# A change to a kernel

A Trainium2 kernel in raw Bass. Each change is traced through the code before it is run; then its result is given, and at the end why.

## The inputs

From the reference program:

~~~python
D_MODEL = 1024
BATCH = 1
SEQ = 512
DEPTH = 1
N_HEADS = 8
QK_NOPE_DIM = 64
QK_ROPE_DIM = 32
V_HEAD_DIM = 64
Q_LORA_RANK = 256
KV_LORA_RANK = 128
ATTN_WIDTH = N_HEADS * V_HEAD_DIM
CONV_WIDTH = 512
CONV_K = 3
N_BRANCH = 2
BRANCH_WIDTH = 512
D_FF = 2816
N_SUB = 3
ROPE_THETA = 10000.0
Q_BLOCK = 128
EPS = 1e-6
IN_COLS = Q_LORA_RANK + KV_LORA_RANK + QK_ROPE_DIM + 3 * CONV_WIDTH + N_BRANCH * D_MODEL
GRID_W = 64
CTX_LEN = 256
D_FOURIER = 256
FOURIER_GROUPS = 4
D_CONV = 256
CONV_WIDTH_2 = 31
N_NA_HEADS = 8
NA_HEAD_DIM = 64
D_NA = N_NA_HEADS * NA_HEAD_DIM
WIN_ROWS = 8
WIN_COLS = 16
QKV_START = D_FOURIER + 2 * D_CONV
KV_START = QKV_START + D_NA
D_IN = QKV_START + 3 * D_NA
D_MIX = D_FOURIER + D_CONV + D_NA
D_FF_2 = 4 * D_MODEL
N_MOD = 6
RMS_EPS = 1e-6
LN_EPS = 1e-5
_drawn_inputs = setup_inputs
def setup_inputs(seed=0):
    out = dict(first_inputs(seed))
    for name, value in second_inputs(seed + 1).items():
        if name != "x":
            out[name + "_2"] = value
    return out
def setup_inputs(seed=0):
    import zlib
    import numpy as np
    out = dict(_drawn_inputs(seed))
    spreads = {}
    factors = {'b_ada': 2.979,
     'q_a_norm': 8.0,
     'kv_a_norm': 8.0,
     'q_norm_nope': 8.0,
     'k_norm_nope': 8.0,
     'q_norm_rope': 8.0,
     'k_norm_rope': 8.0,
     'norm1_g_2': 4.511,
     'conv_dw_b_2': 30.781,
     'conv_norm_g_2': 20.909,
     'conv_norm_b_2': 49.707,
     'conv_pw_b_2': 44.007,
     'na_rpb_2': 8.0,
     'norm2_g_2': 3.664}
    for name, (base, spread) in spreads.items():
        noise = np.random.default_rng([zlib.crc32(name.encode()), seed]).standard_normal(out[name].shape)
        drawn = base * np.exp(spread * noise) if base else spread * noise
        out[name] = __import__('jax').numpy.asarray(drawn.astype(out[name].dtype))
    for name, factor in factors.items():
        out[name] = (out[name] * factor).astype(out[name].dtype)
    return out
~~~

## The kernel

This version passes the check below. Parts that the changes do not touch are left out, as marked.

~~~python
import numpy as np
import concourse.bass as bass
from concourse import mybir
from contextlib import ExitStack, contextmanager
F32 = mybir.dt.float32
F32R = mybir.dt.float32r
I32 = mybir.dt.int32
ALU = mybir.AluOpType
ACT = mybir.ActivationFunctionType
AX = mybir.AxisListType
P = 128
D = 1024
KC = D // P
# ... lines 14 to 20 left out
DQ = DN + DR
# ... lines 22 to 42 left out
STRIP = KC * P
GEM = 256
GEM_RING = 4
FOLD = GEM // 32
FFN_PARTS = [(0, 8), (8, 8), (16, 6)]
FFN_STRIPS = sum(2 * n + KC for _, n in FFN_PARTS)
# ... lines 49 to 52 left out
U_BRANCH = U_GATE + 16
# ... lines 54 to 58 left out
U_MLP = U_OUT2 + KC
MLP_PARTS = 4
STRIPS = U_MLP + MLP_PARTS * 2 * KC
# ... lines 62 to 66 left out
class Tally:
    def __init__(self, sem):
        self.sem, self.n, self.it, self.per, self.start = sem, 0, None, 0, 0
    def enter(self, it, per):
        self.it, self.per, self.start = it, per, self.n
    def leave(self, times):
        assert self.n == self.start + self.per, (self.sem, self.n, self.start, self.per)
        self.n, self.it = self.start + self.per * times, None
    def add(self, k=1):
        self.n += k
        return self.n if self.it is None else self.it * self.per + self.n
@contextmanager
def loop(eng, times, *tallies):
# ... lines 80 to 82 left out
    with eng.Fori(0, times) as it:
        for t, per in tallies:
            t.enter(it, per)
        yield it
        for t, per in tallies:
            t.leave(times)
def block_pair_kernel(nc, a, out):
    with ExitStack() as ctx:
        place = [(nc.sbuf_base + 63) // 64 * 64]
        def sb(name, shape, dt=F32, over=None):
            size = int(np.prod(shape[1:])) * 4
            offset = place[0] if over is None else over
            if over is None:
# ... lines 96 to 120 left out
        GHALF = sb("GHALF", [P, 3 * KC])
# ... lines 122 to 135 left out
        GBUF = sb("GBUF", [P, GEM_RING * KC * GEM], over=scratch)
        GACC = sb("GACC", [P, 2 * GEM], over=scratch + GEM_RING * KC * GEM * 4)
# ... lines 138 to 219 left out
        gem_in = [sem(f"gem_in{i}") for i in range(GEM_RING)]
        gem_done = sem("gem_done")
# ... lines 222 to 336 left out
        def strip_of(t, slot):
            return t[:, slot * STRIP:(slot + 1) * STRIP]
# ... lines 339 to 347 left out
        def gem_ffn0(seq):
            return lambda it, g: it * GEM_RING + (seq + g)
        def gem_up1(part):
            def tile(it, g):
                return it * 2 + (T_ADA + g // 2 + (4 * part if g % 2 else 8 + 8 * part))
            return tile
        def gem_down1(part):
            return lambda it, g: T_ADA + 12 + 8 * part + g
        GEM_PLAN = [[(8, gem_ffn0(8), 4, gem_ffn0(16)), (8, gem_ffn0(20), 4, gem_ffn0(28)), (4, gem_ffn0(32), 0, None)],
                    [(8, gem_up1(0), 4, gem_down1(0)), (8, gem_up1(1), 4, gem_down1(1)), (0, None, 0, None)]]
        GEM_AFTER = (0, 2, 4, 6)
        def up_turn(ups, chunks):
            return 2 if not ups else GEM_RING if ups == chunks else chunks
        T_ADA = 9 * D // GEM
        T_2 = T_ADA + 6 * D // GEM
# ... lines 363 to 366 left out
        def _(sp):
            def load_strip(u, slot, src):
                dst = strip_of(RAW, slot)[:, 0:src.shape[1] * src.shape[2]]
                sp.wait_ge(lo_ready, u + 1)
                sp.dma_start(dst.rearrange("p (k n) -> p k n", k=src.shape[1]), src).then_inc(raw_in[slot], 16)
            def load_gem(slot, src):
                dst = GBUF[:, slot * KC * GEM:(slot + 1) * KC * GEM].rearrange("p (k n) -> p k n", k=KC)
                sp.dma_start(dst, src).then_inc(gem_in[slot], 16)
            def load_strips(u0, count, src):
                with loop(sp, count // RING) as it:
                    for j in range(RING):
                        load_strip(it * RING + (u0 + j), (u0 + j) % RING, src(it * RING + j))
            def load_gem_after(slot, seq, src):
                sp.wait_ge(gem_done, seq - (GEM_RING - 1))
                load_gem(slot, src)
            def load_ffn(u, f, seq, w13, w2, src):
                for part, (c0, chunks) in enumerate(FFN_PARTS):
                    ups, tile_up, downs, tile_down = GEM_PLAN[f][part]
                    per = up_turn(ups, chunks)
                    def turn(it, first=0):
                        for j in range(2 * per):
                            col = (it * per + (j // 2 + c0)) * P + (j % 2) * FF
                            if j >= first:
                                load_strip(it * 2 * per + (u + j), (u + j) % RING, w13[:, :, bass.ds(col, P)])
                            if ups and j % 2 and j // 2 < GEM_RING:
                                load_gem_after(j // 2, it * GEM_RING + (seq + j // 2), src(tile_up(it, j // 2)))
                    if u == U_FFN0:
                        turn(0, LEAD)
                        for it in range(1, chunks // per):
                            turn(it)
                    else:
                        with loop(sp, chunks // per) as it:
                            turn(it)
                    u, seq = u + 2 * chunks, seq + ups
                    for m in range(KC):
                        load_strip(u + m, (u + m) % RING, w2[:, c0:c0 + chunks, m * P:(m + 1) * P])
                        if downs and m in GEM_AFTER:
                            g = GEM_AFTER.index(m)
                            load_gem_after(g, seq + g, src(tile_down(0, g)))
                    u, seq = u + KC, seq + downs
            def rows(dst, names):
                at = 0
                for name in names:
# ... lines 410 to 412 left out
                    sp.dma_start(dst[at:at + n, :], flat.rearrange("(r p) -> r p", p=P)).then_inc(rows_in, 16)
                    at += n
            def ada(t):
                return w_ada[:, :, bass.ds(t * GEM, GEM)]
            def ada2(t):
                return ada_2[:, :, bass.ds((t - T_ADA) * GEM, GEM)]
# ... lines 419 to 422 left out
            for t in range(GEM_RING):
# ... lines 424 to 436 left out
            load_gem_after(0, GEM_RING, ada(GEM_RING))
# ... lines 438 to 446 left out
            at = 0
            for name, n in (("q_norm_nope", DN), ("k_norm_nope", DN), ("q_norm_rope", DR), ("k_norm_rope", DR)):
                sp.dma_start(HEADW[:, at:at + n], a[name].to_broadcast([P, n])).then_inc(head_in, 16)
                at += n
# ... lines 451 to 453 left out
            for part in (0, 2, 1):
                u = U_CONV + 4 * (0, 2, 1)[part]
                load_strips(u, 4, lambda m: w_in[:, :, i3 + part * CW + m * P:i3 + part * CW + (m + 1) * P])
                if part == 0:
# ... lines 458 to 466 left out
            load_ffn(U_FFN1, 1, T_ADA, w13[1], w2[1], ada2)
# ... lines 468 to 486 left out
            for part in range(MLP_PARTS):
                u = U_MLP + 2 * KC * part
                load_strips(u, KC, lambda m: w_mlp1[:, :, bass.ds(m * P + part * D, P)])
                load_strips(u + KC, KC, lambda m: w_mlp2[:, part * KC:(part + 1) * KC, bass.ds(m * P, P)])
# ... lines 491 to 539 left out
        def _(pe):
# ... lines 541 to 543 left out
            def products(dst, slot, blocks, hi, lo, n, cols=P, first=True, last=True):
                for i, (b, k) in enumerate(blocks):
                    w_hi = W_HI[:, slot * STRIP + b * cols:slot * STRIP + (b + 1) * cols]
                    w_lo = W_LO[:, slot * STRIP + b * cols:slot * STRIP + (b + 1) * cols]
# ... lines 548 to 552 left out
            def strip(u, slot, hi, lo, chunks=KC, n=S, cols=P, each=None):
                wait_strip(u)
                for k in range(chunks):
                    if each is not None:
                        pe.wait_ge(each[0], each[1] + k + 1)
                    mm = products(bank[slot][0:cols, 0:n], slot, [(k, k)], hi, lo, n, cols,
                                  first=k == 0, last=k == chunks - 1)
                mm.then_inc(strip_done, 1)
            def strips(u0, count, hi, lo, chunks=KC, n=S, each=None):
                with loop(pe, count // RING) as it:
                    for j in range(RING):
                        strip(it * RING + (u0 + j), (u0 + j) % RING, hi, lo, chunks, n, each=each if j == 0 else None)
            def first_strips(u0, hi, lo, each):
                for j in range(LEAD):
                    wait_strip(u0 + j)
                slots = [(u0 + j) % RING for j in range(LEAD)]
                for k in range(KC):
                    at = [slice(s * STRIP + k * P, s * STRIP + (k + 1) * P) for s in slots]
                    pe.wait_ge(each[0], each[1] + k + 1)
                    for s, cut in zip(slots, at):
# ... lines 573 to 575 left out
                    for s, cut in zip(slots, at):
# ... lines 577 to 579 left out
            def new_strips(u0, count, hi, lo, each):
                first_strips(u0, hi, lo, each)
                strip(u0 + LEAD, (u0 + LEAD) % RING, hi, lo)
                strips(u0 + RING, count - RING, hi, lo)
# ... lines 584 to 600 left out
            def fold(c0, c1, tiles):
                pe.wait_ge(gem_done, tiles)
# ... lines 603 to 608 left out
            def widened(chunks):
                return alo_ready, alo.add(chunks) - chunks
            def ffn(u, after_up, after_down):
                for i, (_, chunks) in enumerate(FFN_PARTS):
                    if i == 0:
                        new_strips(u, 2 * chunks, H_HI, H_LO, normed())
                    else:
                        strips(u, 2 * chunks, H_HI, H_LO)
                    u += 2 * chunks
                    after_up[i]()
                    strips(u, KC, A_HI, A_LO, chunks, each=widened(chunks))
# ... lines 620 to 650 left out
            def mixer1():
# ... lines 652 to 684 left out
                for n in range(2 * H):
                    if n >= 4:
                        pe.wait_ge((turn_act, turn_dve)[n % 2], n // 2 - 1)
                    for t in range(TT):
                        at = (t * H + n // 2) * DQ
                        mm = pe.transpose(bank[4 + n % 4][0:DQ, t * P:(t + 1) * P], (QTOK, KTOK)[n % 2][:, at:at + DQ], IDENT[:, :])
# ... lines 691 to 711 left out
                with loop(pe, KC // RING) as it:
                    for j in range(RING):
                        u = it * RING + (U_BRANCH + j)
                        slot = (U_BRANCH + j) % RING
                        wait_strip(u)
                        products(bank[slot][:, :], slot, [(k, k) for k in range(4)], A_HI, A_LO, S)
                        products(bank[4 + slot][:, :], slot, [(k, k) for k in range(4, KC)], A_HI, A_LO, S).then_inc(strip_done, 1)
                new_strips(U_OUT, KC, H_HI, H_LO, (mhi_ready, 0, mlo_ready, 0))
            def context():
                fold(M_CTX, M_COLS, T_2)
# ... lines 722 to 730 left out
            def mixer2():
# ... lines 732 to 775 left out
                def over_tokens(c):
                    for t in range(TT):
                        for i, table in enumerate((TCOS, TSIN)):
                            at = t * S + (2 * c + i) * P
                            mm = pe.matmul(bank[c][:, :], UC[:, at:at + P], chunk(table, t), start=t + i == 0, stop=t + i == TT)
# ... lines 781 to 826 left out
            def mlp():
                stat()
                spread()
                for part in range(MLP_PARTS):
                    u = U_MLP + 2 * KC * part
                    if part == 0:
# ... lines 833 to 835 left out
                    if part < MLP_PARTS - 1:
# ... lines 837 to 890 left out
            ffn(U_FFN1, [lambda: fold(64, M_2, T_ADA),
                         nothing, lambda: fold(M_2, M_CTX, T_2)], [nothing, context, nothing])
# ... lines 893 to 897 left out
        def _(act):
            def split_hi(u, slot, turn):
                act.wait_ge(raw_in[slot], turn * 16 + 16)
                act.wait_ge(strip_done, u + 1)
                act.activation(strip_of(W_HI, slot), strip_of(RAW, slot), ACT.Copy).then_inc(hi_ready, 1)
            def split_next(u0, it, j):
                u = u0 + j + LEAD
                if not isinstance(it, int) or it * RING + u < STRIPS:
                    split_hi(it * RING + u, u % RING, it + u // RING)
# ... lines 907 to 913 left out
            def norm(shift, between=None):
                for k in range(KC):
# ... lines 916 to 918 left out
                    if between is not None and k % 2:
                        between(k // 2)
            def ffn_up(u0, chunks):
                with loop(act, chunks // 2) as it:
                    for p in range(2):
                        split_next(u0, it, 2 * p)
                        split_next(u0, it, 2 * p + 1)
                        g = u0 + 2 * p
                        act.wait_ge(strip_done, it * RING + (g + 1 + RING))
                        act.activation(SG[:, p * S:(p + 1) * S], bank[g % RING][:, :], ACT.Silu).then_inc(silu_ready, 1)
                        act.wait_ge(bank_free, it * RING + (g + 2 + RING))
                        act.activation(chunk(A_HI, it * 2 + p), HF[:, p * S:(p + 1) * S], ACT.Copy).then_inc(ahi_ready, 1)
            def down(u0, squares):
                if squares:
                    for k in range(KC + 1):
                        if k < KC:
                            split_next(u0, 0, k)
                        if k:
                            act.wait_ge(bank_free, u0 + k + RING)
                            act.wait_ge(sq_used, squares + k - 2)
                            square(k - 1, (k - 1) % 2)
                    return
                with loop(act, KC // RING) as it:
                    for j in range(RING):
                        split_next(u0, it, j)
# ... lines 944 to 964 left out
            def mixer1():
                token_rms()
                norm(24)
                for j in range(4):
                    split_next(U_LATENT, 0, j)
# ... lines 970 to 973 left out
                for j in range(4):
                    split_next(U_CONV, 0, j)
# ... lines 976 to 978 left out
                with loop(act, 2) as it:
                    for j in range(4):
                        split_next(U_CONV + 4, it, j)
# ... lines 982 to 995 left out
                with loop(act, TT, (hsum, 1)) as t:
# ... lines 997 to 999 left out
                    for j in range(RING):
                        split_next(U_GATE, t, j)
# ... lines 1002 to 1019 left out
                with loop(act, KC // RING) as it:
                    for j in range(RING):
                        split_next(U_BRANCH, it, j)
                        act.wait_ge(merged, it * RING + (j + 1))
                        act.activation(chunk(H_HI, it * RING + j), UN[:, j % 2 * S:(j % 2 + 1) * S], ACT.Copy).then_inc(mhi_ready, 1)
                down(U_OUT, 2 * (KC - 1))
            def mixer2():
                act.wait_ge(gem_done, T_2)
                def context_strip(s):
                    split_next(U_CTX, 0, s)
# ... lines 1030 to 1040 left out
                for s in range(len(IN2_COLS)):
                    u = U_IN2 + s
                    split_next(U_IN2, 0, s)
# ... lines 1044 to 1051 left out
                    if s >= 6:
                        act.wait_ge(strip_done, u + 1 + RING)
                        part, c = (s - 6) // 4, (s - 6) % 4
                        if part == 0:
# ... lines 1056 to 1059 left out
                        elif part == 1:
# ... lines 1061 to 1098 left out
                down(U_OUT2, 4 * (KC - 1))
            def mlp():
                token_rms()
                norm(M_2 + 3 * KC)
                for part in range(MLP_PARTS):
                    u = U_MLP + 2 * KC * part
                    with loop(act, KC // RING) as it:
                        for j in range(RING):
                            split_next(u, it, j)
# ... lines 1108 to 1113 left out
                    down(u + KC, 5 * (KC - 1) if part == MLP_PARTS - 1 else 0)
# ... lines 1115 to 1125 left out
                act.wait_ge(cols_turned, i + 1)
                act.activation(dst, bank[b][:, 0:dst.shape[1]], ACT.Copy).then_inc(cols_ready, 1)
            act.sem_inc(bank_free, RING)
            for i in range(3):
                act.wait_ge(pe_gem_done, i + 1)
                act.activation(GROW[:, i * GEM:(i + 1) * GEM], bank[(6, 7, 5)[i]][0:1, 0:GEM], ACT.Copy).then_inc(grow_ready, 1)
            for u in range(LEAD):
                act.wait_ge(raw_in[u], 16)
                act.activation(strip_of(W_HI, u), strip_of(RAW, u), ACT.Copy).then_inc(hi_ready, 1)
            norm(0)
            u = U_FFN0
            for i, (_, chunks) in enumerate(FFN_PARTS):
                ffn_up(u, chunks)
                u += 2 * chunks
                down(u, KC - 1 if i == 2 else 0)
                u += KC
            mixer1()
            token_rms()
            norm(48)
            u = U_FFN1
            for i, (_, chunks) in enumerate(FFN_PARTS):
                ffn_up(u, chunks)
                u += 2 * chunks
                if i == 1:
                    act.wait_ge(ctx_in, 16)
                    for t in range(2):
                        act.activation(SQ[:, :], CTOK[:, t * D:(t + 1) * D], ACT.Square,
                                       accum_out=STAT[:, 200 + t:201 + t]).then_inc(ctx_sq, 1)
                        act.wait_ge(ctx_sq, t + 1)
                    act.activation(STAT[:, 200:202], STAT[:, 200:202], ACT.Sqrt, bias=CONST[:, 0:1],
                                   scale=1.0 / D).then_inc(ctx_std, 1)
                down(u, 3 * (KC - 1) if i == 2 else 0)
                u += KC
                if i == 1:
                    for k in range(KC):
                        act.wait_ge(ctx_full, k + 1)
                        act.activation(chunk(C_HI, k, CTX), chunk(HF, k % 4, CTX), ACT.Copy).then_inc(chi_ready, 1)
            mixer2()
            mlp()
            token_rms(TT - 1)
            act.wait_ge(y_scaled, 1)
            for t in range(TT):
                act.wait_ge(y_turned, t + 1)
                act.activation(YTOK[:, t * D:t * D + S], bank[4 + t][:, :], ACT.Copy,
                               scale=RMS[:, TT + t:TT + t + 1]).then_inc(ytok_act, 1)
        @block.vector
        def _(dve):
            seq = Tally(dve_seq)
            def after(ins):
                ins.then_inc(dve_seq, 1)
                dve.wait_ge(dve_seq, seq.add())
            def split_lo(u, slot):
                dve.wait_ge(hi_ready, u + 1)
                dve.tensor_tensor(strip_of(W_LO, slot), strip_of(RAW, slot), strip_of(W_HI, slot).bitcast(F32),
                                  ALU.subtract).then_inc(lo_ready, 1)
            def split_next(u0, it, j, per=RING):
                u = u0 + j + LEAD
                if not isinstance(it, int) or it * per + u < STRIPS:
                    split_lo(it * per + u, u % RING)
            silu, ahi, nhi, std = Tally(silu_ready), Tally(ahi_ready), Tally(nhi_ready), Tally(std_ready)
            hsq, hstd, rinv = Tally(head_sq), Tally(head_std), Tally(rinv_ready)
            gem_seq = KC + 2
            h_own, alo_own = Tally(h_ready), Tally(alo_ready)
            h_own.n = alo_own.n = 2
            gem_of = [Tally(gem_in[i]) for i in range(GEM_RING)]
            def gem_tile(slot, vec, at):
                g = GBUF[:, slot * KC * GEM:(slot + 1) * KC * GEM]
                acc = GACC[:, 0:GEM], GACC[:, GEM:]
                for k in range(KC):
                    if k < 2:
                        ins = dve.tensor_scalar(acc[k], g[:, k * GEM:(k + 1) * GEM], CSIL[:, vec + k:vec + k + 1], None, ALU.mult)
                    else:
                        dve.wait_ge(dve_seq, seq.add(0) - 1)
                        ins = dve.scalar_tensor_tensor(out=acc[k % 2], in0=g[:, k * GEM:(k + 1) * GEM],
                                                       scalar=CSIL[:, vec + k:vec + k + 1], in1=acc[k % 2],
                                                       op0=ALU.mult, op1=ALU.add)
                    ins.then_inc(dve_seq, 1)
                    seq.add()
                dve.wait_ge(dve_seq, seq.add(0))
                after(dve.tensor_tensor(acc[0], acc[0], acc[1], ALU.add))
# ... lines 1206 to 1217 stand in the diff
                summed[0] += 1
                dve.wait_ge(mod_summed, summed[0])
                after(dve.tensor_tensor(MOD[:, c0:c1], bank[5][:, c0:c1], COL2[:, bias:bias + c1 - c0], ALU.add))
            def factors(dst, scale, weight):
                return dve.scalar_tensor_tensor(out=AMOD[:, dst:dst + KC], in0=MOD[:, scale:scale + KC], scalar=1.0,
                                                in1=COL1[:, weight:weight + KC], op0=ALU.add, op1=ALU.mult)
            def half_gate(i):
                return dve.tensor_scalar(GHALF[:, i * KC:(i + 1) * KC], MOD[:, i * 24 + 16:i * 24 + 24], 0.5, None, ALU.mult)
            def token_factors():
                dve.wait_ge(std_ready, std.add())
                after(dve.reciprocal(RMS[:, TT:], RMS[:, 0:TT]))
                for t in range(TT):
                    dve.tensor_scalar(DIAG[:, t * P:(t + 1) * P], IDENT[:, :], RMS[:, TT + t:TT + t + 1], None,
                                      ALU.mult).then_inc(diag_ready, 1)
            def norm(factor, shift, between=None):
                dve.wait_ge(rinv_ready, rinv.add())
                start = h_own.n
                def normed(k):
                    if k >= 4:
                        dve.wait_ge(h_ready, start + k - 3)
                    dve.scalar_tensor_tensor(out=chunk(NRM, k % 4), in0=chunk(X, k), scalar=AMOD[:, factor + k:factor + k + 1],
                                             in1=bank[4][:, :], op0=ALU.mult, op1=ALU.mult).then_inc(un_ready, 1)
                normed(0)
                normed(1)
                for k in range(KC):
                    dve.wait_ge(nhi_ready, nhi.add())
                    dve.scalar_tensor_tensor(out=chunk(H_LO, k), in0=chunk(NRM, k % 4), scalar=MOD[:, shift + k:shift + k + 1],
                                             in1=chunk(H_HI, k).bitcast(F32), op0=ALU.add, op1=ALU.subtract).then_inc(h_ready, 1)
                    h_own.add()
                    if k + 2 < KC:
# ... lines 1248 to 1261 stand in the diff
                        dve.wait_ge(silu_ready, silu.add())
                        dve.wait_ge(strip_done, it * 2 * per + (g + 2 + RING))
                        dve.tensor_tensor(HF[:, p * S:(p + 1) * S], SG[:, p * S:(p + 1) * S], bank[(g + 1) % RING][:, :],
                                          ALU.mult).then_inc(bank_free, 2)
# ... lines 1266 to 1277 stand in the diff
                                                 in1=chunk(X, it * RING + j), op0=ALU.mult, op1=ALU.add).then_inc(bank_free, 1)
                        if u0 + KC == STRIPS:
# ... lines 1280 to 1289 stand in the diff
                        turn(it, range(RING))
# ... lines 1291 to 1300 stand in the diff
                for n in range(TT * H + 6):
                    if n < TT * H:
                        dve.wait_ge(score_done, n0 + n + 1)
                        if masked is not None:
                            after(masked(n, bank[n % 4]))
                        dve.tensor_reduce(soft(n, 0), bank[n % 4][:, 0:keys(n)], AX.X, ALU.max, negate=True).then_inc(neg_ready, 1)
                    if 0 <= n - 1 < TT * H:
                        m = n - 1
                        dve.wait_ge(exp_done, n0 + m + 1)
                        after(dve.reciprocal(soft(m, 2), soft(m, 1)))
                        p = prob[:, m % 4 * S:m % 4 * S + keys(m)]
                        dve.tensor_scalar(p, p, soft(m, 2), None, ALU.mult).then_inc(prob_ready, 1)
                    if n == 3:
                        meanwhile()
                    if n >= 6 and (n - 5) % (2 * TT) == 0:
                        c = (n - 5) // (2 * TT) - 1
                        dve.wait_ge(ohi_ready, n0 // (2 * TT) + c + 1)
                        output(c, bank[6 + c % 2][:, :]).then_inc(olo_ready, 1)
            def mixer1():
                token_factors()
                norm(A_1 + KC, 24)
                for j in range(4):
                    split_next(U_LATENT, 0, j)
                    dve.wait_ge(strip_done, U_LATENT + j + 1 + RING)
                    cols = DR if j == 3 else P
                    dve.tensor_copy((CQT[:, 0:S], CQT[:, S:2 * S], CKVT[:, :], KRF[:, :])[j],
                                    bank[(U_LATENT + j) % RING][0:cols, :]).then_inc(bank_free, 1)
                ub = [UB[:, j * UPAD:(j + 1) * UPAD] for j in range(4)]
                for j in range(4):
                    ins = dve.memset(ub[j][:, 0:CK - 1], 0.0)
                after(ins)
                for j in range(4):
                    split_next(U_CONV, 0, j)
                    dve.wait_ge(strip_done, U_CONV + j + 1 + RING)
                    dve.tensor_copy(chunk(XV, j), bank[(U_CONV + j) % RING][:, :]).then_inc(bank_free, 1)
                dve.wait_ge(lat_std, 2)
                after(dve.reciprocal(UN[:, S:2 * S], UN[:, S:2 * S]))
                after(dve.reciprocal(RINV[:, :], RINV[:, :]))
                for k in range(2):
                    after(dve.scalar_tensor_tensor(out=chunk(CQT, k), in0=chunk(CQT, k), scalar=COL1[:, V_QA + k:V_QA + k + 1],
                                                   in1=UN[:, S:2 * S], op0=ALU.mult, op1=ALU.mult))
                after(dve.scalar_tensor_tensor(out=CKVT[:, :], in0=CKVT[:, :], scalar=COL1[:, V_KVA:V_KVA + 1],
                                               in1=RINV[:, :], op0=ALU.mult, op1=ALU.mult))
                dve.wait_ge(kr_turned, 1)
                after(dve.tensor_copy(KRT[:, :], bank[6][:, 0:TT * DR]))
                dve.sem_inc(lat_ready, 1)
                for j in range(4):
                    split_next(U_CONV + 4, 0, j)
                    dve.wait_ge(strip_done, U_CONV + 4 + j + 1 + RING)
                    ins = dve.tensor_tensor(ub[j][:, CK - 1:], bank[(U_CONV + j) % RING][:, :], chunk(XV, j), ALU.mult)
                    ins.then_inc(bank_free, 1)
                    dve.wait_ge(bank_free, U_CONV + 4 + j + 1 + RING)
                    taps = [COL1[:, V_CONV + t * 4 + j:V_CONV + t * 4 + j + 1] for t in range(CK)]
                    after(dve.tensor_scalar(chunk(XV, j), ub[j][:, 0:S], taps[0], None, ALU.mult))
                    for t in range(1, CK):
                        after(dve.scalar_tensor_tensor(out=chunk(XV, j), in0=ub[j][:, t:t + S], scalar=taps[t],
                                                       in1=chunk(XV, j), op0=ALU.mult, op1=ALU.add))
                dve.wait_ge(head_in, 16 * 7)
                n = TT * DR // 2
                ang, tmp = ANGLE[:, 0:n], SIN[:, :]
                after(dve.tensor_copy(STAT[:, 100:100 + TT], POS[:, :]))
                for t in range(TT):
                    ins = dve.tensor_scalar(ang[:, t * DR // 2:(t + 1) * DR // 2], FREQ[:, :], STAT[:, 100 + t:101 + t], None, ALU.mult)
                after(ins)
                for i, (quarter, add) in enumerate(((0.0, 0.0), (0.25, np.pi / 2))):
                    r = ANGLE[:, (i + 1) * n:(i + 2) * n]
                    after(dve.tensor_scalar(tmp, ang, 1 / (2 * np.pi), quarter, ALU.mult, ALU.add))
                    after(dve.tensor_scalar(tmp, tmp, ROUND, ROUND, ALU.add, ALU.subtract))
                    src = ang
                    for part in TURN:
                        after(dve.scalar_tensor_tensor(out=r, in0=tmp, scalar=-part, in1=src, op0=ALU.mult, op1=ALU.add))
                        src = r
                    after(dve.tensor_scalar(r, r, float(add), None, ALU.add))
                    after(dve.tensor_scalar(r, r, HALF_TURN, -HALF_TURN, ALU.min, ALU.max))
                dve.sem_inc(angle_ready, 1)
                for j in range(4):
                    split_next(U_CONV + 8, 0, j)
                    dve.wait_ge(strip_done, U_CONV + 8 + j + 1 + RING)
                    dve.tensor_tensor(chunk(XV, j), bank[(U_CONV + j) % RING][:, :], chunk(XV, j), ALU.mult).then_inc(bank_free, 1)
                    dve.wait_ge(bank_free, U_CONV + 8 + j + 1 + RING)
# ... lines 1381 to 1407 left out
                with loop(dve, TT, (seq, 14), (hsq, 3), (hstd, 2)) as t:
                    q, k = heads(chunk(QTOK, t, H * DQ)), heads(chunk(KTOK, t, H * DQ))
                    kr = chunk(KRT, t, DR).unsqueeze(1)
                    split_next(U_GATE, t, 0)
# ... lines 1412 to 1416 left out
                    split_next(U_GATE, t, 1)
# ... lines 1418 to 1422 left out
                    split_next(U_GATE, t, 2)
# ... lines 1424 to 1428 left out
                    split_next(U_GATE, t, 3)
# ... lines 1430 to 1438 left out
                with loop(dve, KC // RING, (seq, 2 * RING)) as it:
                    for j in range(RING):
                        b, un = (U_BRANCH + j) % RING, UN[:, j % 2 * S:(j % 2 + 1) * S]
                        split_next(U_BRANCH, it, j)
# ... lines 1443 to 1450 left out
                down(U_OUT, MOD, 40)
            def mixer2():
                for s in range(4):
                    split_next(U_CTX, 0, s)
                token_factors()
                norm(A_2, M_2, lambda i: split_next(U_CTX + 4, 0, i))
# ... lines 1457 to 1478 left out
                for s in range(len(IN2_COLS)):
                    u = U_IN2 + s
                    split_next(U_IN2, 0, s)
# ... lines 1482 to 1539 left out
                down(U_OUT2, MOD, M_2 + 2 * KC)
            def mlp():
                token_factors()
                norm(A_2 + KC, M_2 + 3 * KC)
                for part in range(MLP_PARTS):
                    u = U_MLP + 2 * KC * part
                    with loop(dve, KC // RING, (silu, RING), (ahi, RING), (alo_own, RING)) as it:
                        for j in range(RING):
                            hf = HF[:, j % 2 * S:(j % 2 + 1) * S]
                            split_next(u, it, j)
# ... lines 1550 to 1557 left out
                    down(u + KC, MOD, M_2 + 5 * KC)
# ... lines 1559 to 1600 left out
            for t in range(5):
                gem_step(t % GEM_RING, t, C_1, t)
# ... lines 1603 to 1607 left out
            dve.sem_inc(gem_done, 3)
# ... lines 1609 to 1615 left out
            ffn(U_FFN1, 1, T_ADA, C_2, 2 * KC, C_CTX, [last_gate, context_rms, second_modulation], [nothing, context, nothing])
# ... lines 1617 to 1664 left out
~~~

## The check

Each version is built for the chip and then run in the instruction-level simulator with its race detector on. The run must end, and the outputs must be finite and agree with the reference within bounds. A version can fail by a data race, a semaphore race, a deadlock, NaN or inf, wrong values, a read of memory that it has not written, or a refusal by the build. The simulator fills memory that was never written with NaN and refuses most reads of bytes that still belong to an earlier tile. The race detector takes semaphore waits and drains, with what follows from them, as order. Queue order serves between TensorE's matmuls and transposes, except in the row-tile case below; on another engine it does not order a compute instruction's write after an earlier compute instruction's read, whatever the distance. It also counts as data races, when nothing orders them, two engines on one PSUM bank and 32-partition quadrant, reads included; two matmuls from different row tiles of one tiling mode into one bank and quadrant; and two Pool instructions in which different Q7 cores both read or both write the same 16 partitions, the cores being counted from each operand's start partition. A wait on an engine's compute instruction covers its earlier compute instructions. Most reads of SBUF or PSUM bytes last written under another tensor's name are refused, padding included.

## Change 1, to the kernel above

~~~diff
--- before.py
+++ after.py
@@ -1206,12 +1206,14 @@
                 after(dve.transpose(GTURN[:, :], acc[0]))
                 return dve.tensor_reduce(FOLDED[:, bass.ds(at * FOLD, FOLD)],
                                          GTURN[:, :].rearrange("p (b i) -> p b i", i=32), AX.X, ALU.add)
-            def gem_step(slot, seq_no, vec, at, also=None):
+            def gem_also(slot, seq_no, vec, at):
+                dve.wait_ge(gem_in[slot], gem_of[slot].add(0) + 16)
+                dve.wait_ge(gem_done, seq_no)
+                after(gem_tile(slot, vec, at + (T_2 - T_ADA)))
+            def gem_step(slot, seq_no, vec, at):
                 dve.wait_ge(gem_in[slot], gem_of[slot].add(16))
                 if not isinstance(seq_no, int) or seq_no:
                     dve.wait_ge(gem_done, seq_no)
-                if also is not None:
-                    after(gem_tile(slot, also, at + (T_2 - T_ADA)))
                 gem_tile(slot, vec, at).then_inc(gem_done, 1)
             summed = [0]
             def mod_columns(c0, c1, bias):
@@ -1248,14 +1250,15 @@
                         normed(k + 2)
                     if between is not None and k % 2:
                         between(k // 2)
-            def ffn_up(u0, chunks, ups, seq_no, vec, tile, also):
+            def ffn_up(u0, chunks, ups, seq_no, vec, tile, also, begin):
                 gem, per = [], up_turn(ups, chunks)
                 if ups:
                     gem = [(t, 16) for t in gem_of] + [(seq, 4 * gem_seq + (2 * (gem_seq + 1) if also is not None else 0))]
+                if begin:
+                    split_next(u0, 0, 0)
                 with loop(dve, chunks // per, (silu, per), (ahi, per), (alo_own, per), *gem) as it:
                     for c in range(per):
                         p, g = c % 2, u0 + 2 * c
-                        split_next(u0, it, 2 * c, 2 * per)
                         split_next(u0, it, 2 * c + 1, 2 * per)
                         dve.wait_ge(alo_ready, alo_own.add(0) - 1)
                         alo_own.add()
@@ -1266,12 +1269,16 @@
                         dve.wait_ge(ahi_ready, ahi.add())
                         dve.tensor_tensor(chunk(A_LO, it * per + c), HF[:, p * S:(p + 1) * S],
                                           chunk(A_HI, it * per + c).bitcast(F32), ALU.subtract).then_inc(alo_ready, 1)
+                        if ups and c < GEM_RING and also is not None and c % 2:
+                            gem_also(c, it * GEM_RING + (seq_no + c), also, tile(it, c))
+                        split_next(u0, it, 2 * c + 2, 2 * per)
                         if ups and c < GEM_RING:
-                            gem_step(c, it * GEM_RING + (seq_no + c), vec, tile(it, c), also if c % 2 else None)
-            def down(u0, gate, gate0, seq_no=0, vec=None, tile=None, gem_at=()):
+                            gem_step(c, it * GEM_RING + (seq_no + c), vec, tile(it, c))
+            def down(u0, gate, gate0, seq_no=0, vec=None, tile=None, gem_at=(), ahead=False, end=True):
                 def turn(it, strips):
                     for j in strips:
-                        split_next(u0, it, j)
+                        if not ahead:
+                            split_next(u0, it, j)
                         dve.wait_ge(strip_done, it * RING + (u0 + j + 1 + RING))
                         dve.scalar_tensor_tensor(out=chunk(X, it * RING + j), in0=bank[(u0 + j) % RING][:, :],
                                                  scalar=gate[:, bass.ds(it * RING + (gate0 + j), 1)],
@@ -1280,10 +1287,12 @@
                             dve.wait_ge(bank_free, u0 + j + 1 + RING)
                             dve.tensor_scalar(chunk(YT, j), chunk(X, j), COL1[:, V_FIN + j:V_FIN + j + 1], None,
                                               ALU.mult).then_inc(y_ready, 1)
+                        if ahead and not (end and j == KC - 1):
+                            split_next(u0, it, j + 1)
                         if j in gem_at:
                             g = gem_at.index(j)
                             gem_step(g, seq_no + g, vec, tile(0, g))
-                if gem_at or u0 + KC == STRIPS:
+                if gem_at or ahead and end or u0 + KC == STRIPS:
                     turn(0, range(KC))
                 else:
                     with loop(dve, KC // RING) as it:
@@ -1291,10 +1300,10 @@
             def ffn(u, f, seq_no, vec, gate0, also, after_up, after_down):
                 for part, (_, chunks) in enumerate(FFN_PARTS):
                     ups, tile_up, downs, tile_down = GEM_PLAN[f][part]
-                    ffn_up(u, chunks, ups, seq_no, vec, tile_up, also)
+                    ffn_up(u, chunks, ups, seq_no, vec, tile_up, also, part == 0)
                     after_up[part]()
                     u, seq_no = u + 2 * chunks, seq_no + ups
-                    down(u, GHALF, gate0, seq_no, vec, tile_down, GEM_AFTER if downs else ())
+                    down(u, GHALF, gate0, seq_no, vec, tile_down, GEM_AFTER if downs else (), True, part == len(FFN_PARTS) - 1)
                     after_down[part]()
                     u, seq_no = u + KC, seq_no + downs
             def attend(n0, keys, masked, prob, output, meanwhile):
~~~

### Trace

**Step 1. The hunks in order.**
- Hunk 1: `gem_step` loses `also`. A new `gem_also` waits on `gem_in[slot]` and `gem_done`, then runs `gem_tile` (GBUF, GACC, GTURN, FOLDED).
- Hunk 2: `ffn_up` gains `begin`. Split index 0 is made before the loop only when `begin` holds, and the per-trip split `2*c` is removed.
- Hunk 3: after the A_LO write come `gem_also` (odd c), split `2*c + 2` and `gem_step`. `down` gains `ahead` and `end`, and its split at j goes when `ahead`.
- Hunk 4: `down` makes split `j + 1` after the X update and before any `gem_step`. The unrolled form is also taken for `ahead and end`.
- Hunk 5: `ffn` passes `part == 0` as `begin`, and `True, part == last` to `down`.
- Touched: W_LO, RAW and W_HI slots, `lo_ready`, `hi_ready`, `gem_in`, `gem_done`, `dve_seq`.

**Step 2. `gem_also` and its counts.** Does `gem_of[slot].add(0) + 16` name the same value as the following `gem_step`'s `add(16)`? Inside the loop `add(0)` gives `it*16 + n`, and adding 16 gives `it*16 + n + 16`, which is what `add(16)` returns. The tally still moves 16 per trip.

For `seq`, `gem_tile` adds 8 for the k loop and 2 for the two `after` calls, so `gem_seq` = 10. `gem_also` adds one more through its own `after`. With per = 4, c = 1 and 3 call it, giving 4\*10 + 2\*11, the constant in `gem`. Part 2 of FFN1 has ups 0 and adds none.

GACC and GTURN reuse: `dve.wait_ge(gem_done, seq_no)` orders `gem_also` after the previous tile's reduce, and its closing `after` orders `gem_step` behind it. GBUF is released only by `gem_step`'s `gem_done`, after both reads. The counts and order hold.

**Step 3. Is every strip split once?** `strip(u0 + LEAD, ...)` followed by `strips(u0 + RING, ...)` makes LEAD = 3 and RING = 4. Split index i of a segment at u0 handles strip u0 + i + 3.

- Part 0: `begin` makes index 0. The loop with per = 4 makes 1..8 in trip 0 and 9..16 in trip 1. Index 16 is `down`'s index 0, since u moves by 16.
- `down`, `end` false: j = 0..7 makes 1..8, and 8 is the next part's index 0, where `begin` is false.
- The last part (chunks 6) makes 1..12, then `down` with `end` makes 1..7. The first split of `mixer1` is then `split_next(U_LATENT, 0, 0)`, the right next strip.

Each `down` with `ahead` is unrolled, by `gem_at` or by `end`: j is 0..7 and `split_next(u0, 0, j + 1)` gives u0 + j + 4, so index 8, where `end` is false, falls at j = 7. The slot `u % RING` is constant across trips because 2\*per is 8, 12 or 4. No strip is lost or doubled.

**Step 4. W_LO overwrite.** Could the earlier split overwrite a W_LO slot the matmuls still read? `split_lo` waits `hi_ready, u + 1`, and ScalarE's `split_hi` waits `strip_done, u + 1` first, meaning strip u - 4 is finished. The order runs through that semaphore, however early VectorE issues.

**Step 5. Split before `gem_step`, against the loader.** Can the raw strip be stuck behind a `load_gem_after` that needs this `gem_step`? In `ffn_up`, split 2c+2 needs load j = 2c+5. The last tile load ahead of it is g = c+1, which waits `gem_done` >= seq+c-2, while tiles through seq+c-1 are finished, so `gem_done` is seq+c.

In `down`, j = 0 needs m = 4, behind g = 1, which waits seq-2. At j = 4 the next part's strip 0 sits behind g = 3, which waits seq, while `gem_done` is seq+2. At j = 6 it sits behind the next part's first tile, waiting seq+1 against seq+3. The loader never depends on the postponed tile.

**Step 6. Split before `after_up`.** The final split of `ffn_up` now precedes `last_gate`, `context_rms` and `second_modulation`. It needs ScalarE's `down` index 0. For i = 0 and 2, ScalarE enters `down` directly. For i = 1 of FFN1 it first waits `ctx_in`, squares CTOK and raises `ctx_std`. The printed waits there are on a DMA and on its own `ctx_sq`, not on VectorE's `context_rms`. Who issues the `ctx_in` DMA is left out, but nothing printed ties it to that routine.

**Step 7. Split before `after_down`.** FFN1 passes `[nothing, context, nothing]` as `after_down`, so `context` runs after part 1's `down`. Formerly VectorE's order was X update 7, `context`, then split index 0 of part 2. Now it is X update 7, then `split_next(u0, 0, 8)`, then `context`. For part 1, `end` is `part == len(FFN_PARTS) - 1` = False, so `ahead and not (end and j == KC - 1)` is true at j = 7.

With u0 the start of part 1's `down`, that split is strip u0+11, waiting `dve.wait_ge(hi_ready, u0 + 12)`. How far does ScalarE get? Its `down(u, 0)` at i = 1 runs `split_next(u0, it, j)` for indices 0..7, strips u0+3 to u0+10, which brings `hi_ready` to u0+11. Before the next `ffn_up` it runs

`act.wait_ge(ctx_full, k + 1)`
`act.activation(chunk(C_HI, k, CTX), chunk(HF, k % 4, CTX), ACT.Copy)`

for eight k. Strip u0+11 is index 0 of the following `ffn_up(u, chunks)`, after that loop. So VectorE needs ScalarE to be past all eight `ctx_full` waits.

**Step 8. Who can raise `ctx_full`?** The body of VectorE's `context` is left out, so can another engine satisfy the wait? `ctx_full` announces context chunks in HF, an SBUF buffer. TensorE has no SBUF write port, as the Trainium skill says on PSUM, and ScalarE is itself waiting.

TensorE's own `context` opens with `fold(M_CTX, M_COLS, T_2)`, producing the context modulation columns in PSUM. The printed code turns folded columns into MOD with VectorE's `mod_columns`, and GpSimd cannot read PSUM. Whatever engine wrote HF, the modulated chunks rest on VectorE's `context`, which is now behind the stuck wait. HF's other printed writer, `ffn_up`, is VectorE too.

The cycle: VectorE waits `hi_ready` u0+12 from ScalarE; ScalarE waits `ctx_full` from work in or after VectorE's `context`. ScalarE's sequence is not in the diff, and its queue is in order, so its later `split_hi` cannot overtake.

**Step 9. The same place in other parts.** FFN0 has no printed ScalarE work between `down` and the next `ffn_up`, so its split 8 is served at once. FFN1 part 0 has `nothing` after `down`, likewise clear. Only part 1 closes the cycle, on every schedule.

**Step 10. Weighing.** Indices, tallies, W_LO order and the loader hold. The moved split at FFN1 part 1, j = 7, crosses `context` while ScalarE still performs its context copies before the matching high split. The forecast is a hang there; the remaining doubt is the unseen increment of `ctx_full`.

Verdict before the run: it deadlocks (chance of passing: 6 in 100).

### Result

The version deadlocked.

~~~text
DeadlockException: Deadlock detected!
simulate(): machine quiescent with 24 timeline(s) still parked — deadlock:
  core 0 I-13319: parked on SemWait { wait: SyncWait { sync_type: semaphore, id: 104, ant_name: Some("hi_ready"), wait_mode: sem_ge_imm, wait_value: Some(168), wait_reg: None }, receive_overhead_ns: 7 }
  core 0 I-14917: parked on SemWait { wait: SyncWait { sync_type: semaphore, id: 105, ant_name: Some("lo_ready"), wait_mode: sem_ge_reg, wait_value: None, wait_reg: Some("SP_tmp_989") }, receive_overhead_ns: 0 }
  core 0 I-1696: parked on SemWait { wait: SyncWait { sync_type: semaphore, id: 129, ant_name: Some("sq_ready"), wait_mode: sem_ge_imm, wait_value: Some(25), wait_reg: None }, receive_overhead_ns: 35 }
  core 0 I-4820: parked on SemWait { wait: SyncWait { sync_type: semaphore, id: 178, ant_name: Some("ctx_mod"), wait_mode: sem_ge_imm, wait_value: Some(1), wait_reg: None }, receive_overhead_ns: 29 }
[cut]
~~~

## Trying a fix

Step 7 found it: VectorE's `hi_ready` wait for 168 is `u0 + 12` with part 1's `down` at `u0` = 156, namely `U_FFN1` (116) plus 40. Split index 8 must follow `context`, so this `down` should end without it and part 2 should begin with it.

~~~diff
--- before.py
+++ after.py
@@ -1301,8 +1301,9 @@
                 for part, (_, chunks) in enumerate(FFN_PARTS):
                     ups, tile_up, downs, tile_down = GEM_PLAN[f][part]
-                    ffn_up(u, chunks, ups, seq_no, vec, tile_up, also, part == 0)
+                    ffn_up(u, chunks, ups, seq_no, vec, tile_up, also, part == 0 or f == 1 and part == 2)
                     after_up[part]()
                     u, seq_no = u + 2 * chunks, seq_no + ups
-                    down(u, GHALF, gate0, seq_no, vec, tile_down, GEM_AFTER if downs else (), True, part == len(FFN_PARTS) - 1)
+                    down(u, GHALF, gate0, seq_no, vec, tile_down, GEM_AFTER if downs else (), True,
+                         part == len(FFN_PARTS) - 1 or f == 1 and part == 1)
                     after_down[part]()
                     u, seq_no = u + KC, seq_no + downs
~~~

In FFN1, part 1 now makes splits 1 to 7, `context` runs, and part 2 makes split 0 before its loop, so each strip is still split once and ScalarE can reach its copies. Part 1's `down` was already unrolled by `gem_at`, so no tally changes. The other early splits remain. What could still fail is the split ahead of `context_rms`, should the left-out `ctx_in` load depend on it, or a hidden race; both look unlikely. Chance of passing: 88 in 100.

The patched version passed the check.

The run confirms that moving this one split back behind `context` cures the fault; the patched version was not run on a chip. It gives up the early split at that boundary and keeps all the others. The run included the split ahead of `context_rms` that the forecast worried about. The try's value of 116 for `U_FFN1` rests partly on left-out lines, though the printed strip loops add up to it.

## Why change 1 failed

The deciding rule comes from the code and the Trainium skill's page on PSUM: ScalarE and VectorE queues are strict FIFO, so a later increment cannot pass a parked wait. In the kernel before the change, this split stood in the next `ffn_up`, after `context`, which kept the two queues out of a cycle. A chip would hang as well (not run).

The trace in hindsight. The forecast was right, by the real cause. Steps 7 and 8 decided it, and both hold. The `gem` tally of 40 + 22, the split ranges and the margins that step 5 gives for `down` recount correctly. Step 5's formula for `ffn_up` is one tile short for c = 2 and 3 in the last turn before a `down` that also loads tiles. At c = 3 the strip is that `down`'s m = 3, behind the tile load after m = 2; with seq the turn's first tile, that load waits for `gem_done` >= seq+2 while `gem_done` is seq+3, so the step's conclusion stands.

Step 8 rested on left-out lines for who raises `ctx_full`; the parked `ctx_mod` wait fits it without naming the engine. Step 6 left open who issues the `ctx_in` DMA. The patched version still makes the last split of part 1's `ffn_up` before `context_rms`, and it passed, so that order does not hang.

To carry over. When a wait on another engine's semaphore is moved earlier, check every call it now precedes, such as `after_down`, against what the other engine must wait for before it raises that semaphore.
